# A change to a kernel

A Trainium2 kernel in Tile. Each change is traced through the code before it is run; then its result is given, and at the end why.

## The inputs

From the reference program:

~~~python
D_MODEL = 1024
BATCH = 1
SEQ = 2048
DEPTH = 1
D_PLE = 256
A_HEADS = 4
A_DK = 128
A_DV = 128
A_WIDTH = A_HEADS * A_DK
B_HEADS = 8
B_DH = 64
B_WIDTH = B_HEADS * B_DH
D_MIX = A_WIDTH + B_WIDTH
IN_WIDTHS = (A_WIDTH, A_WIDTH, A_HEADS * A_DV, A_HEADS * A_DV,
             B_WIDTH, B_WIDTH, B_WIDTH, B_WIDTH)
D_IN = sum(IN_WIDTHS)
CHUNK = 64
Q_BLOCK = 128
EPS = 1e-6
kernel_name = "hymba_hgrn2_stickbreaking_trunk"
_first_inputs = setup_inputs
_narrow_inputs = setup_inputs
_drawn_inputs = setup_inputs
def setup_inputs(seed: int = 0) -> dict:
    key = jax.random.key(seed)
    ks = jax.random.split(key, 14)
    f32 = jnp.float32
    nrm = lambda k, shape, s: jax.random.normal(k, shape, f32) * s
    return {
        "x": nrm(ks[0], (BATCH, SEQ, D_MODEL), 1.0),
        "p": nrm(ks[1], (DEPTH, BATCH, SEQ, D_PLE), 1.0),
        "norm_mix": 1.0 + nrm(ks[2], (DEPTH, D_MODEL), 0.02),
        "w_in": nrm(ks[3], (DEPTH, D_MODEL, D_IN), D_MODEL ** -0.5),
        "a_out_norm": 1.0 + nrm(ks[4], (DEPTH, A_HEADS * A_DV), 0.02),
        "b_out_norm": 1.0 + nrm(ks[5], (DEPTH, B_WIDTH), 0.02),
        "w_out": nrm(ks[6], (DEPTH, D_MIX, D_MODEL), 0.5 * D_MIX ** -0.5),
        "lb_logits": nrm(ks[7], (DEPTH, A_WIDTH), 0.1),
        "ple_gate_norm": 1.0 + nrm(ks[8], (DEPTH, D_MODEL), 0.02),
        "w_ple_gate": nrm(ks[9], (DEPTH, D_MODEL, D_MODEL), D_MODEL ** -0.5),
        "w_ple_proj": nrm(ks[10], (DEPTH, D_PLE, D_MODEL), D_PLE ** -0.5),
        "ple_post_norm": 1.0 + nrm(ks[11], (DEPTH, D_MODEL), 0.02),
        "final_norm": 1.0 + nrm(ks[12], (D_MODEL,), 0.02),
    }
def setup_inputs(seed=0):
    import zlib
    import numpy as np
    out = dict(_first_inputs(seed))
    spreads = {}
    factors = {}
    for name, (base, spread) in spreads.items():
        noise = np.random.default_rng([zlib.crc32(name.encode()), seed]).standard_normal(out[name].shape)
        drawn = base * np.exp(spread * noise) if base else spread * noise
        out[name] = __import__('jax').numpy.asarray(drawn.astype(out[name].dtype))
    for name, factor in factors.items():
        out[name] = (out[name] * factor).astype(out[name].dtype)
    return out
def setup_inputs(seed=0):
    out = dict(_narrow_inputs(seed))
    wider = {'norm_mix': 7.94,
     'a_out_norm': 12.0,
     'b_out_norm': 12.0,
     'ple_gate_norm': 12.0,
     'ple_post_norm': 6.91,
     'final_norm': 3.25}
    for name, times in wider.items():
        mean = out[name].mean()
        out[name] = (mean + times * (out[name] - mean)).astype(out[name].dtype)
    return out
def setup_inputs(seed=0):
    import zlib
    import numpy as np
    out = dict(_drawn_inputs(seed))
    spreads = {}
    factors = {}
    for name, (base, spread) in spreads.items():
        noise = np.random.default_rng([zlib.crc32(name.encode()), seed]).standard_normal(out[name].shape)
        drawn = base * np.exp(spread * noise) if base else spread * noise
        out[name] = __import__('jax').numpy.asarray(drawn.astype(out[name].dtype))
    for name, factor in factors.items():
        out[name] = (out[name] * factor).astype(out[name].dtype)
    return out
~~~

## The kernel

This version passes the check below. Parts that the changes do not touch are left out, as marked.

~~~python
from contextlib import ExitStack
import concourse.bass as bass
import concourse.tile as tile
from concourse import mybir
from concourse.masks import make_identity
from concourse._compat import with_exitstack
F32 = mybir.dt.float32
F16 = mybir.dt.float16
I32 = mybir.dt.int32
AF = mybir.ActivationFunctionType
ALU = mybir.AluOpType
PSUM = bass.MemoryType.PSUM
DRAM = bass.MemoryType.DRAM
P = 128
D = 1024
KD = D // P
CH = 512
EPS = 1e-6
NLEV = 7
WIN = 3
SX, SW, SY, SQ, SK, SV, SKB, SQF, SS, SA, SH, SP = 6, 4, 1, 1, 1, 2, 8, 2, 0, 10, 0, 1
def p2(e):
    return float(2.0 ** e)
# ... lines 24 to 30 left out
):
    nc = tc.nc
    S = x_nat.shape[0]
    NB = S // P
    NC = S // CH
    CB = CH // P
    W1 = WIN * P + 1
    AX = mybir.AxisListType.X
    cst = ctx.enter_context(tc.tile_pool(name="cst", bufs=1))
    xpool = ctx.enter_context(tc.tile_pool(name="xpool", bufs=1))
    wpool = ctx.enter_context(tc.tile_pool(name="wpool", bufs=2))
    kv = ctx.enter_context(tc.tile_pool(name="kv", bufs=1))
    wk = ctx.enter_context(tc.tile_pool(name="wk", bufs=1))
    dram = ctx.enter_context(tc.tile_pool(name="dram", bufs=1, space=DRAM))
    ps_pj = ctx.enter_context(tc.tile_pool(name="ps_pj", bufs=2, space=PSUM))
    ps_a = ctx.enter_context(tc.tile_pool(name="ps_a", bufs=4, space=PSUM))
    ps_o = ctx.enter_context(tc.tile_pool(name="ps_o", bufs=1, space=PSUM))
    ps_t = ctx.enter_context(tc.tile_pool(name="ps_t", bufs=1, space=PSUM))
    def b2(name, shape=(P, CH), dt=F32):
        return wk.tile(list(shape), dt, name=name, tag="b2", bufs=12)
    def e3(name, shape):
        return wk.tile(list(shape), F32, name=name, tag="e3", bufs=6)
    def s1(name, shape=(P, CH)):
        return wk.tile(list(shape), F16, name=name, tag="s1", bufs=22)
    def raw(name, shape=(P, CH)):
        return wk.tile(list(shape), F32, name=name, tag="raw", bufs=6)
    def pa(name, shape=(P, CH)):
        return ps_a.tile(list(shape), F32, name=name, tag="a")
    def split(hi, lo, src, scale):
        nc.scalar.activation(hi, src, AF.Copy, scale=scale)
        nc.vector.scalar_tensor_tensor(lo, src, scale, hi, op0=ALU.mult, op1=ALU.subtract)
    def rsqrt(ss, n, scale, eps, post=1.0):
        v = wk.tile([P, n], F32, name="rs_v", tag=f"rs_v{n}", bufs=2)
        y = wk.tile([P, n], F32, name="rs_y", tag=f"rs_y{n}", bufs=4)
        t = wk.tile([P, n], F32, name="rs_t", tag=f"rs_t{n}", bufs=2)
        nc.vector.tensor_scalar(v, ss, scale, eps, op0=ALU.mult, op1=ALU.add)
        nc.vector.tensor_scalar(t.bitcast(I32), v.bitcast(I32), 1, None, op0=ALU.arith_shift_right)
        nc.vector.tensor_scalar(y.bitcast(I32), t.bitcast(I32), -1, 0x5F3759DF, op0=ALU.mult, op1=ALU.add)
        for it in range(3):
            nc.vector.tensor_tensor(t, y, y, op=ALU.mult)
            nc.vector.scalar_tensor_tensor(t, t, -0.5, v, op0=ALU.mult, op1=ALU.mult)
            nc.vector.scalar_tensor_tensor(y, t, 1.5, y, op0=ALU.add, op1=ALU.mult)
        if post != 1.0:
            nc.vector.tensor_scalar(y, y, post, None, op0=ALU.mult)
        return y
    def small(name, n, bufs=4):
        return wk.tile([P, n], F32, name=name, tag=name, bufs=bufs)
    ident = cst.tile([P, P], F32, name="ident")
    make_identity(nc, ident)
    ones = cst.tile([P, P], F32, name="ones")
    nc.gpsimd.memset(ones, p2(SX))
    gm = cst.tile([P, KD], F32, name="gm")
    gy = cst.tile([P, KD], F32, name="gy")
    gg = cst.tile([P, KD], F32, name="gg")
    for t, src in ((gm, g_mix), (gy, g_y), (gg, g_gate)):
        nc.scalar.dma_start(t, src)
        nc.gpsimd.tensor_scalar(t, t, p2(SW), None, op0=ALU.mult)
    lb = cst.tile([P, 4], F32, name="lb")
    nc.scalar.dma_start(lb, lb_l)
    oml = cst.tile([P, 4], F32, name="oml")
    flag = cst.tile([P, 2], F32, name="flag")
    nc.gpsimd.memset(flag, 0.0)
    dt_ = lambda name, shape, dt=F16: dram.tile(shape, dt, name=name)
    yh_d, yl_d = dt_("yh_d", [NC, P, KD, CH]), dt_("yl_d", [NC, P, KD, CH])
    qh_d, ql_d = dt_("qh_d", [4, P, S]), dt_("ql_d", [4, P, S])
    kh_d, kl_d = dt_("kh_d", [4, P, S]), dt_("kl_d", [4, P, S])
    vh_d, vl_d = dt_("vh_d", [4, P, NB, P]), dt_("vl_d", [4, P, NB, P])
    gs_d = dt_("gs_d", [4, P, S], F32)
    class Weights:
        def __init__(self, src, gain, pool, tags):
            self.src, self.gain = src, gain
            self.h = pool.tile([P, KD, CH], F16, name="wh", tag=tags[0])
            self.l = pool.tile([P, KD, CH], F16, name="wl", tag=tags[1])
            self.r = {}
        def load(self, k):
            self.r[k] = raw("wr")
            nc.sync.dma_start(self.r[k], self.src[:, k, :])
        def split(self, k):
            g = self.gain[:, k : k + 1]
            nc.scalar.activation(self.h[:, k, :], self.r[k], AF.Copy, scale=g)
            nc.vector.scalar_tensor_tensor(self.l[:, k, :], self.r[k], g, self.h[:, k, :], op0=ALU.mult, op1=ALU.subtract)
        def prepare(self, ks):
            for k in ks:
                self.load(k)
                self.split(k)
    groups = []
    for i in range(4):
        groups += [("B", i), ("A", i)]
    order = [(g, c) for g in range(8) for c in reversed(range(NC))]
    ws = {}
    def w_new(n):
        if n < 9:
            ws[n] = Weights(w_in[n], gm, wpool, ("wh", "wl")) if n < 8 else Weights(w_out[0], gy, wpool, ("wh", "wl"))
        else:
            src, gain = {9: (w_out[1], gy), 10: (w_gate[0], gg), 11: (w_gate[1], gg)}[n]
# ... lines 126 to 161 stand in the diff
    nc.scalar.activation(sm, sm, AF.Exp)
    nc.vector.reciprocal(tot, sm)
    nc.vector.tensor_tensor(sm, sm, tot, op=ALU.mult)
    nc.vector.tensor_tensor(oml, sm, sm, op=ALU.subtract)
    nc.vector.tensor_scalar(oml, oml, -1.0, 1.0, op0=ALU.mult, op1=ALU.add)
    masks = cst.tile([P, NLEV, 64], F32, name="masks")
    nc.gpsimd.memset(masks, 1.0)
    for lv in range(NLEV):
        B = 1 << lv
        nb = 64 // B
        m = masks[:, lv, :] if nb == 1 else masks[:, lv, :].rearrange("p (n b) -> p n b", b=B)
        pat = lambda v: [[0, B]] if nb == 1 else [[v, nb], [0, B]]
        nc.gpsimd.affine_select(m, m, pat(-2 * B), ALU.is_ge, 0.0, base=-B, channel_multiplier=1)
        nc.gpsimd.affine_select(m, m, pat(2 * B), ALU.is_ge, 0.0, base=2 * B - 1, channel_multiplier=-1)
    reset = cst.tile([P, 2, W1], F32, name="reset")
    nc.gpsimd.memset(reset, 0.0)
    for hd in range(2):
        nc.gpsimd.tensor_copy(reset[:, hd, 1 : P + 1], ident)
    UN = p2(-SX - SW)
    def passes(w, c):
# ... lines 182 to 203 stand in the diff
        nc.sync.dma_start(yl_d[c, :, eg, :], yl)
    def gate_silu(gs, ps, half):
        sg = wk.tile([P, 2, P], F32, name="sg", tag="sg", bufs=2)
# ... lines 207 to 234 stand in the diff
        for t in kp[0]:
# ... lines 236 to 372 stand in the diff
            if n_ == WIN:
                fl = lambda t: t.rearrange("p h w -> p (h w)")
                nc.vector.tensor_tensor_scan(fl(pr_), fl(f), fl(reset), 0.0, op0=ALU.mult, op1=ALU.max)
            else:
# ... lines 377 to 460 stand in the diff
            junk = s1("junk")
# ... lines 462 to 494 stand in the diff
        for half in range(2):
            ot = b2("ot")
            nc.vector.scalar_tensor_tensor(ot, h[half], rf, gfin[:, hss[half]], op0=ALU.mult, op1=ALU.mult)
            nc.sync.dma_start(out[rows, hss[half]], ot)
    def p_parts(src, w):
        parts = []
        for k in range(2):
            ptr, hi, lo = raw("ptr", (P, w)), s1("ph", (P, w)), s1("pl", (P, w))
            nc.sync.dma_start(ptr, src(k))
# ... lines 504 to 523 stand in the diff
    nc.tensor.matmul(fps, ones[:, 0:1], ind, start=True, stop=True)
    fsum = small("fsum", 1, 1)
    nc.vector.tensor_reduce(fsum[0:1], fps, axis=AX, op=ALU.add)
    fint = wk.tile([1, 1], I32, name="fint")
    nc.vector.tensor_scalar(fint, fsum[0:1], 0.0, None, op0=ALU.is_gt)
    far = nc.values_load(fint[0:1, 0:1], min_val=0, max_val=1)
    def full_rows(rs, gkv, gyt, cc, bb):
        r0 = cc * CH + bb * P
        rows = bass.ds(r0, P)
        yh, yl = gyt[:, :, 0:P], gyt[:, :, P : 2 * P]
        part = lambda t, ks: t[bass.ds(cc, 1), :, ks, bass.ds(bb * P, P)].rearrange("o p k t -> (o p) k t")
        nc.sync.dma_start(yh[:, 0:4, :], part(yh_d, slice(0, 4)))
        nc.sync.dma_start(yl[:, 0:4, :], part(yl_d, slice(0, 4)))
        nc.vector.memset(rs, 0.0)
        nc.vector.tensor_copy(rs[:, rows], ident)
        for pr in range(4):
            q = [s1("gq", (P, P)) for i in range(2)]
            kk = [t[:, 0:S] for t in gkv]
            vv = [t[:, S : 2 * S].rearrange("p (b c) -> p b c", c=P) for t in gkv]
            gsb = b2("ggs", (P, P))
            for t, src in zip(q, (qh_d, ql_d)):
                nc.sync.dma_start(t, src[pr, :, rows])
            for t, src in zip(kk + vv, (kh_d, kl_d, vh_d, vl_d)):
                nc.sync.dma_start(t, src[pr])
            nc.sync.dma_start(gsb, gs_d[pr, :, rows])
            op = ps_o.tile([P, 2, 64], F32, name="gop", tag="o")
            for hd in range(2):
                rr = slice(64 * hd, 64 * hd + 64)
                carry = None
                for m in range(NC):
                    ms = slice(m * CH, (m + 1) * CH)
                    z = pa("gz")
                    for n, (a, b2_) in enumerate(((q[0], kk[0]), (q[0], kk[1]), (q[1], kk[0]))):
                        nc.tensor.matmul(z, a[rr, :], b2_[rr, ms], start=n == 0, stop=n == 2)
                    f, sg = b2("gf"), b2("gsg")
                    nc.scalar.activation(f, z, AF.Sigmoid, scale=-ZS)
                    nc.scalar.activation(sg, z, AF.Sigmoid, scale=ZS)
                    new = e3("gpr", (P, CH + 1))
                    if m == 0:
                        nc.vector.memset(new[:, 0:1], 0.0)
                    else:
                        nc.vector.tensor_copy(new[:, 0:1], carry[:, CH : CH + 1])
                    carry = new
                    nc.vector.tensor_tensor_scan(carry[:, 1:], f, rs[:, ms], carry[:, 0:1], op0=ALU.mult, op1=ALU.max)
                    nc.vector.tensor_tensor(sg, sg, carry[:, 0:CH], op=ALU.mult)
                    at = pa("gat", (P, CB, P))
                    for j in range(CB):
                        nc.tensor.transpose(at[:, j, :], sg[:, j * P : (j + 1) * P], ident)
                    ath, atl = s1("gath", (P, CB, P)), s1("gatl", (P, CB, P))
                    split(ath, atl, at, p2(SA))
                    for j in range(CB):
                        s_ = m * CB + j
                        vs = [v[:, s_, rr] for v in vv]
                        for n, (a, b2_) in enumerate(((ath, vs[0]), (ath, vs[1]), (atl, vs[0]))):
# ... lines 578 to 580 left out
            ss = small("gss", 2, 1)
# ... lines 582 to 587 left out
            tp = ps_t.tile([P, P], F32, name="gtp", tag="t")
            nc.tensor.transpose(tp, y.rearrange("p h d -> p (h d)"), ident)
            split(yh[:, 4 + pr, :], yl[:, 4 + pr, :], tp, p2(SY))
        pp = p_parts(lambda k: p_t[bass.ds(cc, 1), :, k, bass.ds(bb * P, P)].rearrange("o p t -> (o p) t"), P)
# ... lines 592 to 599 left out
def lay_out(x, p, norm_mix, w_in, a_out_norm, b_out_norm, w_out, lb_logits,
# ... lines 601 to 603 left out
    S = x.shape[1]
    xr = x[0][::-1]
    pr = p[0, 0][::-1]
    tt = lambda a: c_(a.reshape(S // CH, CH, -1, P).transpose(0, 3, 2, 1))
    wt = lambda w: c_(w.reshape(-1, P, w.shape[1]).transpose(1, 0, 2))
    col = lambda g: c_(g.reshape(-1, P).T)
    w = w_in[0]
    aq, af, ai, ag, bq, bk, bv, bg = (w[:, i * 512 : (i + 1) * 512] for i in range(8))
    gr = []
    for i in range(4):
        s = slice(i * P, (i + 1) * P)
        for parts in ((bq, bk, bv, bg), (af, aq, ai, ag)):
# ... lines 616 to 624 left out
def kernel(**inputs):
# ... lines 626 to 630 left out
    args = [nc.dram_tensor(n, a.shape, mybir.dt.from_np(a.dtype), kind="ExternalInput").ap() for n, a in arrays.items()]
    S = arrays["x_nat"].shape[0]
    args.append(nc.dram_tensor("out", (S, D), F32, kind="ExternalOutput").ap())
# ... lines 634 to 637 left out
~~~

## The check

Each version is built for the chip and then run in the instruction-level simulator with its race detector on. The run must end, and the outputs must be finite and agree with the reference within bounds. A version can fail by a data race, a semaphore race, a deadlock, NaN or inf, wrong values, a read of memory that it has not written, or a refusal by the build. The simulator fills memory that was never written with NaN and refuses most reads of bytes that still belong to an earlier tile. Tile gives a tile its slot at its first write; tiles of one tag take their slots in the order in which the code first writes them, while other ready work may be reordered; a deadlock over slots is found when the kernel is built. The race detector takes semaphore waits and drains, with what follows from them, as order. Queue order serves between TensorE's matmuls and transposes, except in the row-tile case below; on another engine it does not order a compute instruction's write after an earlier compute instruction's read, whatever the distance. It also counts as data races, when nothing orders them, two engines on one PSUM bank and 32-partition quadrant, reads included; two matmuls from different row tiles of one tiling mode into one bank and quadrant; and two Pool instructions in which different Q7 cores both read or both write the same 16 partitions, the cores being counted from each operand's start partition. A wait on an engine's compute instruction covers its earlier compute instructions. Most reads of SBUF or PSUM bytes last written under another tensor's name are refused, padding included.

## Change 1, to the kernel above

~~~diff
--- before.py
+++ after.py
@@ -126,36 +126,84 @@
             c = NC - 1 - (n - 9)
             tags = (f"xh{c}", f"xl{c}") if c >= 1 else (f"xe{n}h", f"xe{n}l")
             ws[n] = Weights(src, gain, xpool, tags)
+    clock = [0.0]
+    def mm(out_, lhsT, rhs, start, stop):
+        nc.tensor.matmul(out_, lhsT, rhs, start=start, stop=stop)
+        clock[0] += rhs.free_size() / 2400.0 + 0.003
+    def mm3(out_, pairs):
+        for n, (x_, y_) in enumerate(pairs):
+            mm(out_, x_, y_, n == 0, n == len(pairs) - 1)
+    def tr(out_, in_):
+        nc.tensor.transpose(out_, in_, ident)
+        clock[0] += 0.109
+    class Task:
+        def __init__(self, gen, after=0.0):
+            self.gen, self.ready = gen, clock[0] + after
+    tasks = []
+    def spawn(gen, after=0.0):
+        tasks.append(Task(gen, after))
+    def step_tasks():
+        for t in tasks:
+            if t.ready <= clock[0]:
+                try:
+                    t.ready = clock[0] + next(t.gen)
+                    t.ready = max(t.ready, clock[0])
+                except StopIteration:
+                    tasks.remove(t)
+                return True
+        return False
+    def run(stream):
+        for _ in stream:
+            while step_tasks():
+                pass
+    def drain():
+        while tasks:
+            if not step_tasks():
+                clock[0] = min(t.ready for t in tasks)
     xh, xl = {}, {}
     def prep_x(c, extra=None):
         ss = small("ssx", CB, 2)
         hs_ = small("ssx2", 2 * CB, 2)
+        xt = {}
+        def load_t(k):
+            if k < KD:
+                xt[k] = raw("xt")
+                nc.sync.dma_start(xt[k], x_t[c, :, k, :])
         for b in range(CB):
             for hf in range(2):
                 xn = raw("xn")
                 nc.sync.dma_start(xn, x_nat[c * CH + b * P : c * CH + (b + 1) * P, hf * CH : (hf + 1) * CH])
                 junk = s1("junk")
                 nc.scalar.activation(junk, xn, AF.Square, accum_out=hs_[:, 2 * b + hf : 2 * b + hf + 1])
+            yield 0.5
+        load_t(0)
+        load_t(1)
         nc.vector.tensor_reduce(ss, hs_.rearrange("p (b h) -> p b h", h=2), axis=AX, op=ALU.add)
         r = rsqrt(ss, CB, 1.0 / D, EPS)
-        bc = pa("bc")
+        dgs = []
         for b in range(CB):
             dg = wk.tile([P, P], F32, name="dg", tag="dg", bufs=2)
             nc.vector.tensor_scalar(dg, ident, r[:, b : b + 1], None, op0=ALU.mult)
+            if b == 0:
+                yield 3.0
+                bc = pa("bc")
             nc.tensor.matmul(bc[:, b * P : (b + 1) * P], ones, dg, start=True, stop=True)
+        bcs = b2("bcs")
+        nc.scalar.copy(bcs, bc)
         xh[c] = xpool.tile([P, KD, CH], F16, name="xh", tag=f"xh{c}")
         xl[c] = xpool.tile([P, KD, CH], F16, name="xl", tag=f"xl{c}")
         for k in range(KD):
-            xt = raw("xt")
-            nc.sync.dma_start(xt, x_t[c, :, k, :])
+            load_t(k + 2)
             if extra is not None:
                 extra(k)
             xs = b2("xs")
-            nc.vector.tensor_tensor(xs, xt, bc, op=ALU.mult)
+            nc.vector.tensor_tensor(xs, xt[k], bcs, op=ALU.mult)
             nc.scalar.copy(xh[c][:, k, :], xs)
             (nc.gpsimd if k % 2 else nc.vector).tensor_tensor(xl[c][:, k, :], xs, xh[c][:, k, :], op=ALU.subtract)
+            yield 1.2
     w_new(0)
-    prep_x(NC - 1, lambda k: ws[0].prepare([k]))
+    for _ in prep_x(NC - 1, lambda k: ws[0].prepare([k])):
+        pass
     sm = cst.tile([P, 4], F32, name="sm")
     tot = cst.tile([P, 4], F32, name="tot")
     nc.vector.tensor_tensor(sm, lb, lb, op=ALU.subtract)
@@ -182,22 +230,27 @@
         for k in range(KD):
             for a, b in ((w.h, xh[c]), (w.h, xl[c]), (w.l, xh[c])):
                 yield k, a, b
-    def proj_t(w, c, col):
-        ps = ps_pj.tile([P, CH], F32, name="pj", tag="pj")
+    def proj_t(w, c, cols, res):
+        pss = [ps_pj.tile([P, CH], F32, name="pj", tag="pj") for _ in cols]
         for n, (k, a, b) in enumerate(passes(w, c)):
-            nc.tensor.matmul(ps, a[:, k, col : col + P], b[:, k, :], start=n == 0, stop=n == 3 * KD - 1)
-        return ps
-    def proj_n(w, c, half):
+            for ps, col in zip(pss, cols):
+                mm(ps, a[:, k, col : col + P], b[:, k, :], n == 0, n == 3 * KD - 1)
+            if n % 3 == 2:
+                yield
+        res.extend(pss)
+    def proj_n(w, c, half, res):
         ps = ps_pj.tile([P, 2, 256], F32, name="pj", tag="pj")
         for i in range(2):
             b0 = (half * 2 + i) * P
             for n, (k, a, b) in enumerate(passes(w, c)):
-                nc.tensor.matmul(ps[:, i, :], b[:, k, b0 : b0 + P], a[:, k, 256:512], start=n == 0, stop=n == 3 * KD - 1)
-        return ps
+                mm(ps[:, i, :], b[:, k, b0 : b0 + P], a[:, k, 256:512], n == 0, n == 3 * KD - 1)
+                if n % 6 == 5:
+                    yield
+        res.append(ps)
     def y_out(y, eg, c):
         tp = ps_t.tile([P, CH], F32, name="tp", tag="t")
         for b in range(CB):
-            nc.tensor.transpose(tp[:, b * P : (b + 1) * P], y[:, b, :], ident)
+            tr(tp[:, b * P : (b + 1) * P], y[:, b, :])
         yh, yl = s1("yh"), s1("yl")
         split(yh, yl, tp, p2(SY))
         nc.sync.dma_start(yh_d[c, :, eg, :], yh)
@@ -207,28 +260,73 @@
         nc.scalar.activation(sg, ps[:, :, P:256], AF.Sigmoid, scale=UN)
         nc.vector.scalar_tensor_tensor(gs[:, 2 * half : 2 * half + 2, :], ps[:, :, P:256], UN, sg, op0=ALU.mult, op1=ALU.mult)
     pending = {}
-    def proj_A(g, h, c):
+    kvt = {}
+    def two_tiles(u, w, c, use):
+        if u == 0:
+            res = []
+            yield from proj_t(w, c, [0, P], res)
+            for i in range(2):
+                use(i, res[i])
+        else:
+            for i in range(2):
+                res = []
+                yield from proj_t(w, c, [i * P], res)
+                use(i, res[0])
+    def proj_A(u, g, h, c):
         w = ws[g]
-        ps = proj_t(w, c, 0)
-        k_, f_ = b2("k_"), b2("f_")
-        nc.scalar.activation(k_, ps, AF.Sigmoid, scale=-UN)
-        nc.vector.tensor_scalar(k_, k_, oml[:, h : h + 1], None, op0=ALU.mult)
-        nc.vector.tensor_scalar(f_, k_, -1.0, 1.0, op0=ALU.mult, op1=ALU.add)
-        ps = proj_t(w, c, P)
-        q_, sq = b2("q_"), b2("sq")
-        nc.scalar.activation(sq, ps, AF.Sigmoid, scale=UN)
-        nc.vector.scalar_tensor_tensor(q_, ps, UN, sq, op0=ALU.mult, op1=ALU.mult)
+        k_, f_, q_ = b2("k_"), b2("f_"), b2("q_")
+        def use(i, ps):
+            if i == 0:
+                nc.scalar.activation(k_, ps, AF.Sigmoid, scale=-UN)
+                nc.vector.tensor_scalar(k_, k_, oml[:, h : h + 1], None, op0=ALU.mult)
+                nc.vector.tensor_scalar(f_, k_, -1.0, 1.0, op0=ALU.mult, op1=ALU.add)
+            else:
+                sq = b2("sq")
+                nc.scalar.activation(sq, ps, AF.Sigmoid, scale=UN)
+                nc.vector.scalar_tensor_tensor(q_, ps, UN, sq, op0=ALU.mult, op1=ALU.mult)
+        yield from two_tiles(u, w, c, use)
         vh, vl = s1("vh", (P, CB, P)), s1("vl", (P, CB, P))
         gs = b2("gs", (P, CB, P))
-        for half in range(2):
-            ps = proj_n(w, c, half)
+        spawn(mix_A(h, c, k_, f_, q_, vh, vl, gs), 1.0)
+        for half in range(2):
+            res = []
+            yield from proj_n(w, c, half, res)
             s2 = slice(2 * half, 2 * half + 2)
-            split(vh[:, s2, :], vl[:, s2, :], ps[:, :, 0:P], UN * p2(SV))
-            gate_silu(gs, ps, half)
-        pending[(g, c)] = (k_, f_, q_, vh, vl, gs)
+            split(vh[:, s2, :], vl[:, s2, :], res[0][:, :, 0:P], UN * p2(SV))
+            gate_silu(gs, res[0], half)
+    def proj_B(u, g, pr, c):
+        w = ws[g]
+        if c == NC - 1:
+            t = [kv.tile([P, KD * CH], F16, name="bkv", tag=f"bkv{i}") for i in range(2)]
+            kvt["k"] = [a[:, 0:S] for a in t]
+            kvt["v"] = [a[:, S : 2 * S].rearrange("p (b d) -> p b d", d=P) for a in t]
+        kt = dict(kvt)
+        cs = slice(c * CH, (c + 1) * CH)
+        qh, ql = s1("bqh"), s1("bql")
+        def use(i, ps):
+            if i == 0:
+                split(qh, ql, ps, UN * p2(SQ))
+            else:
+                split(kt["k"][0][:, cs], kt["k"][1][:, cs], ps, UN * p2(SK))
+        yield from two_tiles(u, w, c, use)
+        gs = b2("gs", (P, CB, P))
+        spawn(mix_B(pr, c, qh, ql, kt, gs), 1.5)
+        for half in range(2):
+            res = []
+            yield from proj_n(w, c, half, res)
+            s2 = slice(c * CB + 2 * half, c * CB + 2 * half + 2)
+            split(kt["v"][0][:, s2, :], kt["v"][1][:, s2, :], res[0][:, :, 0:P], UN * p2(SV))
+            gate_silu(gs, res[0], half)
+        nc.sync.dma_start(qh_d[pr, :, cs], qh)
+        nc.sync.dma_start(ql_d[pr, :, cs], ql)
+        nc.sync.dma_start(gs_d[pr, :, cs], gs.rearrange("p b d -> p (b d)"))
+        if c == 0:
+            nc.sync.dma_start(kh_d[pr], kt["k"][0])
+            nc.sync.dma_start(kl_d[pr], kt["k"][1])
+            nc.sync.dma_start(vh_d[pr], kt["v"][0])
+            nc.sync.dma_start(vl_d[pr], kt["v"][1])
     state = {}
-    def mix_A(g, h, c):
-        k_, f_, q_, vh, vl, gs = pending.pop((g, c))
+    def mix_A(h, c, k_, f_, q_, vh, vl, gs):
         sc = b2("sc", (P, CB, P))
         nc.gpsimd.memset(sc, 0.0)
         kp = [(s1("kp"), s1("kp")) for i in range(2)]
@@ -236,137 +334,119 @@
             nc.gpsimd.memset(t, 0.0)
         qh, ql = s1("qh"), s1("ql")
         split(qh, ql, q_, p2(SQF))
-        kh, kl = kp[1]
-        split(kh, kl, k_, p2(SKB))
+        split(kp[1][0], kp[1][1], k_, p2(SKB))
+        nc.gpsimd.tensor_tensor(q_, q_, f_, op=ALU.mult)
+        v4 = lambda t, B: t.rearrange("p (n h b) -> p n h b", h=2, b=B)
+        q3 = lambda t, B: t.rearrange("p (n b) -> p n b", b=B)
+        T = {0: f_}
+        qc = {}
+        def parts(lv):
+            B = 1 << lv
+            qc[lv] = s1("qch", (P, CH // 2)), s1("qcl", (P, CH // 2))
+            split(q3(qc[lv][0], B), q3(qc[lv][1], B), v4(q_, B)[:, :, 0, :], p2(SQF))
+            if lv > 0:
+                kh, kl = kp[(lv + 1) % 2]
+                split(v4(kh, B)[:, :, 1, :], v4(kl, B)[:, :, 1, :], v4(k_, B)[:, :, 1, :], p2(SKB))
+        def update(lv):
+            B = 1 << lv
+            nb = CH // (2 * B)
+            T2 = T[lv].rearrange("p (n h) -> p n h", h=2)
+            bcast = lambda i: T2[:, :, i : i + 1].broadcast_to([P, nb, B])
+            nc.vector.tensor_tensor(v4(q_, B)[:, :, 0, :], v4(q_, B)[:, :, 0, :], bcast(1), op=ALU.mult)
+            nc.gpsimd.tensor_tensor(v4(k_, B)[:, :, 1, :], v4(k_, B)[:, :, 1, :], bcast(0), op=ALU.mult)
+            T[lv + 1] = wk.tile([P, nb], F32, name="Tn", tag=f"T{lv}")
+            nc.vector.tensor_tensor(T[lv + 1], T2[:, :, 0], T2[:, :, 1], op=ALU.mult)
+        yield 1.5
         dps = pa("dps", (P, CB, P))
         for b in range(CB):
-            s1_ = slice(b * P, (b + 1) * P)
-            for n, (a, bb) in enumerate(((kh, qh), (kh, ql), (kl, qh))):
-                nc.tensor.matmul(dps[:, b, :], a[:, s1_], bb[:, s1_], start=n == 0, stop=n == 2)
+            r_ = slice(b * P, (b + 1) * P)
+            kh, kl = kp[1]
+            mm3(dps[:, b, :], [(kh[:, r_], qh[:, r_]), (kh[:, r_], ql[:, r_]), (kl[:, r_], qh[:, r_])])
         nc.vector.copy_predicated(sc, ident.bitcast(I32).unsqueeze(1).broadcast_to([P, CB, P]), dps)
-        nc.gpsimd.tensor_tensor(q_, q_, f_, op=ALU.mult)
-        T = f_
+        parts(0)
+        update(0)
+        yield 1.5
         for lv in range(NLEV):
             B = 1 << lv
-            nb = CH // (2 * B)
-            v4 = lambda t: t.rearrange("p (n h b) -> p n h b", h=2, b=B)
-            q3 = lambda t: t.rearrange("p (n b) -> p n b", b=B)
-            qch, qcl = s1("qch", (P, CH // 2)), s1("qcl", (P, CH // 2))
-            split(q3(qch), q3(qcl), v4(q_)[:, :, 0, :], p2(SQF))
             kh, kl = kp[(lv + 1) % 2]
-            if lv > 0:
-                split(v4(kh)[:, :, 1, :], v4(kl)[:, :, 1, :], v4(k_)[:, :, 1, :], p2(SKB))
+            qch, qcl = qc.pop(lv)
             lps = pa("lps", (P, CB, 64))
             for b in range(CB):
-                s1_ = slice(b * P, (b + 1) * P)
+                r_ = slice(b * P, (b + 1) * P)
                 s2 = slice(b * 64, (b + 1) * 64)
-                for n, (a, bb) in enumerate(((kh, qch), (kh, qcl), (kl, qch))):
-                    nc.tensor.matmul(lps[:, b, :], a[:, s1_], bb[:, s2], start=n == 0, stop=n == 2)
+                mm3(lps[:, b, :], [(kh[:, r_], qch[:, s2]), (kh[:, r_], qcl[:, s2]), (kl[:, r_], qch[:, s2])])
             dst = sc.rearrange("p c (n h b) -> p c n h b", h=2, b=B)[:, :, :, 0, :]
-            msk = masks[:, lv, :].bitcast(I32).rearrange("p (n b) -> p n b", b=B)
+            msk = masks[:, lv, :].bitcast(I32)
             if lv == 0:
-                nc.vector.copy_predicated(
-                    dst[:, :, :, 0], masks[:, lv, :].bitcast(I32).unsqueeze(1).broadcast_to([P, CB, 64]), lps)
+                nc.vector.copy_predicated(dst[:, :, :, 0], msk.unsqueeze(1).broadcast_to([P, CB, 64]), lps)
             elif B == 64:
-                nc.vector.copy_predicated(
-                    dst[:, :, 0, :], masks[:, lv, :].bitcast(I32).unsqueeze(1).broadcast_to([P, CB, 64]), lps)
+                nc.vector.copy_predicated(dst[:, :, 0, :], msk.unsqueeze(1).broadcast_to([P, CB, 64]), lps)
             else:
                 for b in range(CB):
-                    nc.vector.copy_predicated(dst[:, b], msk, lps[:, b].rearrange("p (n b) -> p n b", b=B))
-            T2 = T.rearrange("p (n h) -> p n h", h=2)
-            bcast = lambda i: T2[:, :, i : i + 1].broadcast_to([P, nb, B])
-            nc.vector.tensor_tensor(v4(q_)[:, :, 0, :], v4(q_)[:, :, 0, :], bcast(1), op=ALU.mult)
-            nc.gpsimd.tensor_tensor(v4(k_)[:, :, 1, :], v4(k_)[:, :, 1, :], bcast(0), op=ALU.mult)
-            Tn = wk.tile([P, nb], F32, name="Tn", tag=f"T{lv}")
-            nc.vector.tensor_tensor(Tn, T2[:, :, 0], T2[:, :, 1], op=ALU.mult)
-            T = Tn
+                    nc.vector.copy_predicated(dst[:, b], q3(msk, B), q3(lps[:, b], B))
+            if lv + 1 < NLEV:
+                parts(lv + 1)
+                update(lv + 1)
+            yield 1.8
         qh, ql = s1("qh"), s1("ql")
         split(qh, ql, q_, p2(SQF))
         sch, scl = s1("sch", (P, CB, P)), s1("scl", (P, CB, P))
         split(sch, scl, sc, p2(SS - SQF - SKB))
         kt = pa("kt", (P, CB, P))
         for b in range(CB):
-            nc.tensor.transpose(kt[:, b, :], k_[:, b * P : (b + 1) * P], ident)
+            tr(kt[:, b, :], k_[:, b * P : (b + 1) * P])
         kth, ktl = s1("kth", (P, CB, P)), s1("ktl", (P, CB, P))
         split(kth, ktl, kt, p2(SKB))
+        yield 1.8
+        sp = ps_t.tile([P, CB, P], F32, name="sp", tag="t")
+        for b in reversed(range(CB)):
+            mm3(sp[:, b, :], [(kth[:, b, :], vh[:, b, :]), (kth[:, b, :], vl[:, b, :]), (ktl[:, b, :], vh[:, b, :])])
         op = ps_o.tile([P, CB, P], F32, name="op", tag="o")
         first = c == NC - 1
         if first:
             state[h] = wk.tile([P, P], F32, name="st_")
         st_ = state[h]
+        ss = small("ssA", CB)
         for b in reversed(range(CB)):
-            s1_ = slice(b * P, (b + 1) * P)
+            r_ = slice(b * P, (b + 1) * P)
             start_ = first and b == CB - 1
-            mm = [(sch[:, b, :], vh[:, b, :]), (sch[:, b, :], vl[:, b, :]), (scl[:, b, :], vh[:, b, :])]
-            if not start_:
+            pairs = [(sch[:, b, :], vh[:, b, :]), (sch[:, b, :], vl[:, b, :]), (scl[:, b, :], vh[:, b, :])]
+            if start_:
+                nc.vector.tensor_copy(st_, sp[:, b, :])
+            else:
                 sh = wk.tile([P, P], F16, name="sh", bufs=2)
                 sl = wk.tile([P, P], F16, name="sl", bufs=2)
                 split(sh, sl, st_, p2(SS - SQF - SKB))
-                mm += [(qh[:, s1_], sh), (qh[:, s1_], sl), (ql[:, s1_], sh)]
-            for n, (a, bb) in enumerate(mm):
-                nc.tensor.matmul(op[:, b, :], a, bb, start=n == 0, stop=n == len(mm) - 1)
-            sp = ps_t.tile([P, P], F32, name="sp", tag="t")
-            for n, (a, bb) in enumerate(((kth, vh), (kth, vl), (ktl, vh))):
-                nc.tensor.matmul(sp, a[:, b, :], bb[:, b, :], start=n == 0, stop=n == 2)
-            if start_:
-                nc.vector.tensor_copy(st_, sp)
-            else:
-                nc.vector.scalar_tensor_tensor(st_, st_, T[:, b : b + 1], sp, op0=ALU.mult, op1=ALU.add)
-        ss = small("ssA", CB)
-        for b in range(CB):
+                pairs += [(qh[:, r_], sh), (qh[:, r_], sl), (ql[:, r_], sh)]
+                nc.vector.scalar_tensor_tensor(st_, st_, T[NLEV][:, b : b + 1], sp[:, b, :], op0=ALU.mult, op1=ALU.add)
+                yield 1.2
+            mm3(op[:, b, :], pairs)
             junk = s1("junkA", (P, P))
             nc.scalar.activation(junk, op[:, b, :], AF.Square, accum_out=ss[:, b : b + 1])
         r = rsqrt(ss, CB, 1.0 / P, EPS * p2(2 * (SS + SV)))
         y = b2("y", (P, CB, P))
         for b in range(CB):
             nc.vector.scalar_tensor_tensor(y[:, b, :], op[:, b, :], r[:, b : b + 1], gs[:, b, :], op0=ALU.mult, op1=ALU.mult)
+        yield 5.0
         y_out(y, h, c)
-    kvt = {}
-    def proj_B(g, pr, c):
-        w = ws[g]
-        if c == NC - 1:
-            t = [kv.tile([P, KD * CH], F16, name="bkv", tag=f"bkv{i}") for i in range(2)]
-            kvt["k"] = [a[:, 0:S] for a in t]
-            kvt["v"] = [a[:, S : 2 * S].rearrange("p (b d) -> p b d", d=P) for a in t]
-        ps = proj_t(w, c, 0)
-        qh, ql = s1("bqh"), s1("bql")
-        split(qh, ql, ps, UN * p2(SQ))
-        ps = proj_t(w, c, P)
-        cs = slice(c * CH, (c + 1) * CH)
-        split(kvt["k"][0][:, cs], kvt["k"][1][:, cs], ps, UN * p2(SK))
-        gs = b2("gs", (P, CB, P))
-        for half in range(2):
-            ps = proj_n(w, c, half)
-            s2 = slice(c * CB + 2 * half, c * CB + 2 * half + 2)
-            split(kvt["v"][0][:, s2, :], kvt["v"][1][:, s2, :], ps[:, :, 0:P], UN * p2(SV))
-            gate_silu(gs, ps, half)
-        nc.sync.dma_start(qh_d[pr, :, cs], qh)
-        nc.sync.dma_start(ql_d[pr, :, cs], ql)
-        nc.sync.dma_start(gs_d[pr, :, cs], gs.rearrange("p b d -> p (b d)"))
-        if c == 0:
-            nc.sync.dma_start(kh_d[pr], kvt["k"][0])
-            nc.sync.dma_start(kl_d[pr], kvt["k"][1])
-            nc.sync.dma_start(vh_d[pr], kvt["v"][0])
-            nc.sync.dma_start(vl_d[pr], kvt["v"][1])
-        pending[(g, c)] = (qh, ql, dict(kvt), gs)
+        done(h, c)
     ZS = p2(-SQ - SK) / 8.0
-    def mix_B(g, pr, c):
-        qh, ql, kt, gs = pending.pop((g, c))
-        kh, kl = kt["k"]
+    def mix_B(pr, c, qh, ql, kt, gs):
         op = ps_o.tile([P, CB, 2, 64], F32, name="op", tag="o")
-        for b in reversed(range(CB)):
+        left = [CB]
+        def block(b):
             bg = c * CB + b
             n_ = min(WIN, NB - bg)
             w_ = n_ * P
             win = slice(bg * P, bg * P + w_)
             s1_ = slice(b * P, (b + 1) * P)
+            kh, kl = kt["k"]
             sg, f = e3("sgB", (P, 2, WIN * P)), e3("fB", (P, 2, W1))
             nc.gpsimd.memset(f[:, :, 0:1], 0.0)
             for hd in range(2):
                 rr = slice(64 * hd, 64 * hd + 64)
                 z = pa("z")
-                for n, (a, bb) in enumerate(((qh, kh), (qh, kl), (ql, kh))):
-                    nc.tensor.matmul(z[:, :w_], a[rr, s1_], bb[rr, win], start=n == 0, stop=n == 2)
+                mm3(z[:, :w_], [(a[rr, s1_], bb[rr, win]) for a, bb in ((qh, kh), (qh, kl), (ql, kh))])
                 nc.scalar.activation(f[:, hd, 1 : 1 + w_], z[:, :w_], AF.Sigmoid, scale=-ZS)
                 nc.scalar.activation(sg[:, hd, :w_], z[:, :w_], AF.Sigmoid, scale=ZS)
             pr_ = e3("prB", (P, 2, W1))
@@ -377,84 +457,68 @@
                 for hd in range(2):
                     nc.vector.tensor_tensor_scan(
                         pr_[:, hd, : w_ + 1], f[:, hd, : w_ + 1], reset[:, hd, : w_ + 1], 0.0, op0=ALU.mult, op1=ALU.max)
+            nc.gpsimd.tensor_tensor(sg[:, :, :w_], sg[:, :, :w_], pr_[:, :, :w_], op=ALU.mult)
             if bg + WIN < NB:
                 nc.gpsimd.tensor_tensor(flag, flag, pr_[:, :, WIN * P], op=ALU.add)
-            nc.gpsimd.tensor_tensor(sg[:, :, :w_], sg[:, :, :w_], pr_[:, :, :w_], op=ALU.mult)
+            yield 5.5
+            ats = []
             for hd in range(2):
                 at = pa("at", (P, WIN, P))
                 for j in range(n_):
-                    nc.tensor.transpose(at[:, j, :], sg[:, hd, j * P : (j + 1) * P], ident)
+                    tr(at[:, j, :], sg[:, hd, j * P : (j + 1) * P])
                 ath, atl = s1("ath", (P, WIN, P)), s1("atl", (P, WIN, P))
                 split(ath[:, :n_, :], atl[:, :n_, :], at[:, :n_, :], p2(SA))
-                mm = []
+                ats.append((ath, atl))
+            yield 2.0
+            for hd, (ath, atl) in enumerate(ats):
+                pairs = []
                 for j in range(n_):
                     vh, vl = (t[:, bg + j, 64 * hd : 64 * hd + 64] for t in kt["v"])
-                    mm += [(ath[:, j, :], vh), (ath[:, j, :], vl), (atl[:, j, :], vh)]
-                for n, (a, bb) in enumerate(mm):
-                    nc.tensor.matmul(op[:, b, hd, :], a, bb, start=n == 0, stop=n == len(mm) - 1)
-        sqt = b2("sqt", (P, CB * 2, 64))
-        op8 = op.rearrange("p b h d -> p (b h) d")
-        nc.scalar.activation(sqt, op8, AF.Square)
-        ss = small("ssB", CB * 2)
-        nc.vector.tensor_reduce(ss, sqt, axis=AX, op=ALU.add)
-        r = rsqrt(ss, CB * 2, 1.0 / 64, EPS * p2(2 * (SA + SV)))
-        gr = b2("gr", (P, CB * 2, 64))
-        nc.gpsimd.tensor_tensor(gr, gs.rearrange("p b (h d) -> p (b h) d", h=2), r.unsqueeze(2).broadcast_to([P, CB * 2, 64]), op=ALU.mult)
-        y = b2("y", (P, CB, P))
-        nc.vector.tensor_tensor(y.rearrange("p b (h d) -> p (b h) d", h=2), op8, gr, op=ALU.mult)
-        y_out(y, 4 + pr, c)
-    def proj(u):
-        g, c = order[u]
-        kind, i = groups[g]
-        (proj_A if kind == "A" else proj_B)(g, i, c)
-    def mixer(u):
-        g, c = order[u]
-        kind, i = groups[g]
-        (mix_A if kind == "A" else mix_B)(g, i, c)
-    last = len(order) - 1
-    for u, (g, c) in enumerate(order):
-        i0 = NC - 1 - c
-        if c == NC - 1:
-            w_new(g + 1)
-        if g == 0 and c > 0:
-            prep_x(c - 1)
-        if u:
-            mixer(u - 1)
-        proj(u)
-        ws[g + 1].prepare(range(KD * i0 // NC, KD * (i0 + 1) // NC))
-        if g == 7 and i0 < 3 and c > 0:
-            w_new(9 + i0)
-            ws[9 + i0].prepare(range(KD))
-    for n in range(9, 12):
-        if n not in ws:
-            w_new(n)
-            ws[n].prepare(range(KD))
-    mixer(last)
-    gw = wpool.tile([P, 2, D], F32, name="gw", tag="wh")
-    nc.sync.dma_start(gw[:, 0, :], g_post.broadcast_to([P, D]))
-    nc.sync.dma_start(gw[:, 1, :], g_fin.broadcast_to([P, D]))
-    gpost, gfin = gw[:, 0, :], gw[:, 1, :]
-    wp = wpool.tile([P, 2, 2, D], F16, name="wp", tag="wl")
-    wph, wpl = wp[:, 0], wp[:, 1]
-    for k in range(2):
-        for hf in range(2):
-            hs = slice(hf * CH, (hf + 1) * CH)
-            wpr = raw("wpr")
-            nc.sync.dma_start(wpr, w_ple[:, k, hs])
-            split(wph[:, k, hs], wpl[:, k, hs], wpr, p2(SW))
-    def nat_proj(pool, tag, lh, ll, nk, w):
-        res = []
+                    pairs += [(ath[:, j, :], vh), (ath[:, j, :], vl), (atl[:, j, :], vh)]
+                mm3(op[:, b, hd, :], pairs)
+            left[0] -= 1
+            if left[0] == 0:
+                spawn(finish())
+        def finish():
+            sqt = b2("sqt", (P, CB * 2, 64))
+            op8 = op.rearrange("p b h d -> p (b h) d")
+            nc.scalar.activation(sqt, op8, AF.Square)
+            ss = small("ssB", CB * 2)
+            nc.vector.tensor_reduce(ss, sqt, axis=AX, op=ALU.add)
+            r = rsqrt(ss, CB * 2, 1.0 / 64, EPS * p2(2 * (SA + SV)))
+            gr = b2("gr", (P, CB * 2, 64))
+            nc.gpsimd.tensor_tensor(gr, gs.rearrange("p b (h d) -> p (b h) d", h=2), r.unsqueeze(2).broadcast_to([P, CB * 2, 64]), op=ALU.mult)
+            y = b2("y", (P, CB, P))
+            nc.vector.tensor_tensor(y.rearrange("p b (h d) -> p (b h) d", h=2), op8, gr, op=ALU.mult)
+            yield 7.0
+            y_out(y, 4 + pr, c)
+            done(4 + pr, c)
+        for b in reversed(range(CB)):
+            spawn(block(b))
+            yield 5.5
+    hss = [slice(0, CH), slice(CH, D)]
+    fin = {}
+    yt = {}
+    def done(eg, c):
+        if eg != groups[7][1] + (4 if groups[7][0] == "B" else 0):
+            return
+        n = NC - 1 - c
+        pool, tags = ((kv, ("bkv0", "bkv1")), (xpool, ("xh0", "xl0")))[n % 2]
+        if n < 2:
+            yt[c] = [pool.tile([P, KD, CH], F16, name="fy", tag=t) for t in tags]
+        else:
+            yt[c] = yt[c + 2]
+    def nat_proj(pool, tag, lh, ll, nk, w, res):
         for half in range(2):
             ps = pool.tile([P, CH], F32, name="np", tag=tag)
             n = 0
             for k in range(nk):
                 wh_, wl_ = w(half, k)
                 for a, bb in ((lh(k), wh_), (lh(k), wl_), (ll(k), wh_)):
-                    nc.tensor.matmul(ps, a, bb, start=n == 0, stop=n == 3 * nk - 1)
+                    mm(ps, a, bb, n == 0, n == 3 * nk - 1)
                     n += 1
+                yield
             res.append(ps)
-        return res
-    hss = [slice(0, CH), slice(CH, D)]
     def row_rsqrt(srcs, scale, eps, post=1.0):
         s2, s_ = small("ss2", 2), small("ss1", 1)
         for half in range(2):
@@ -462,33 +526,41 @@
             nc.scalar.activation(junk, srcs[half], AF.Square, accum_out=s2[:, half : half + 1])
         nc.vector.tensor_tensor(s_, s2[:, 0:1], s2[:, 1:2], op=ALU.add)
         return rsqrt(s_, 1, scale, eps, post)
-    def final_block(yh, yl, ph, pl, rows):
-        ops_ = nat_proj(ps_pj, "pj", yh, yl, KD, lambda half, k: (ws[8 + half].h[:, k, :], ws[8 + half].l[:, k, :]))
-        h = []
-        for half in range(2):
-            xn = raw("xn_f")
-            nc.sync.dma_start(xn, x_nat[rows, hss[half]])
+    def final_out(st, yh, yl, ph, pl, rows):
+        xn = []
+        for half in range(2):
+            xn.append(raw("xn_f"))
+            nc.sync.dma_start(xn[half], x_nat[rows, hss[half]])
+        ops_ = []
+        yield from nat_proj(ps_pj, "pj", yh, yl, KD, lambda half, k: (ws[8 + half].h[:, k, :], ws[8 + half].l[:, k, :]), ops_)
+        h = st["h"] = []
+        for half in range(2):
             h.append(b2("h_f"))
-            nc.vector.scalar_tensor_tensor(h[half], ops_[half], p2(-SY - SW), xn, op0=ALU.mult, op1=ALU.add)
-        rg = row_rsqrt(h, 1.0 / D, EPS, post=p2(-SH - SW))
-        ht = []
+            nc.vector.scalar_tensor_tensor(h[half], ops_[half], p2(-SY - SW), xn[half], op0=ALU.mult, op1=ALU.add)
+        st["rg"] = row_rsqrt(h, 1.0 / D, EPS, post=p2(-SH - SW))
+        pps = []
+        yield from nat_proj(ps_a, "a", ph, pl, 2, lambda half, k: (wph[:, k, hss[half]], wpl[:, k, hss[half]]), pps)
+        rp = row_rsqrt(pps, 1.0 / D, EPS * p2(2 * (SP + SW)))
+        st["pe"] = []
+        for half in range(2):
+            st["pe"].append(e3("pe", (P, CH)))
+            nc.vector.scalar_tensor_tensor(st["pe"][half], pps[half], rp, gpost[:, hss[half]], op0=ALU.mult, op1=ALU.mult)
+    def final_tr(st):
+        ht = st["ht"] = []
         for half in range(2):
             tp = pa("htp", (P, 4, P))
             for j in range(4):
-                nc.tensor.transpose(tp[:, j, :], h[half][:, j * P : (j + 1) * P], ident)
+                tr(tp[:, j, :], st["h"][half][:, j * P : (j + 1) * P])
             ht.append((s1("hth", (P, 4, P)), s1("htl", (P, 4, P))))
             split(ht[half][0], ht[half][1], tp, p2(SH))
-        pps = nat_proj(ps_a, "a", ph, pl, 2, lambda half, k: (wph[:, k, hss[half]], wpl[:, k, hss[half]]))
-        rp = row_rsqrt(pps, 1.0 / D, EPS * p2(2 * (SP + SW)))
-        pe = []
-        for half in range(2):
-            pe.append(e3("pe", (P, CH)))
-            nc.vector.scalar_tensor_tensor(pe[half], pps[half], rp, gpost[:, hss[half]], op0=ALU.mult, op1=ALU.mult)
-        gps = nat_proj(ps_a, "a", lambda k: ht[k // 4][0][:, k % 4, :], lambda k: ht[k // 4][1][:, k % 4, :], KD,
-                       lambda half, k: (ws[10 + half].h[:, k, :], ws[10 + half].l[:, k, :]))
+    def final_gate(st, rows):
+        ht, h, pe = st["ht"], st["h"], st["pe"]
+        gps = []
+        yield from nat_proj(ps_a, "a", lambda k: ht[k // 4][0][:, k % 4, :], lambda k: ht[k // 4][1][:, k % 4, :], KD,
+                            lambda half, k: (ws[10 + half].h[:, k, :], ws[10 + half].l[:, k, :]), gps)
         for half in range(2):
             gt = e3("gt", (P, CH))
-            nc.scalar.activation(gt, gps[half], AF.Sigmoid, scale=rg)
+            nc.scalar.activation(gt, gps[half], AF.Sigmoid, scale=st["rg"])
             nc.gpsimd.tensor_tensor(pe[half], gt, pe[half], op=ALU.mult)
             nc.vector.tensor_tensor(h[half], h[half], pe[half], op=ALU.add)
         rf = row_rsqrt(h, 1.0 / D, EPS)
@@ -504,20 +576,79 @@
             split(hi, lo, ptr, p2(SP))
             parts.append((hi, lo))
         return parts
-    yt = []
-    for i in range(2):
-        pool, tags = ((kv, ("bkv0", "bkv1")), (xpool, ("xh0", "xl0")))[i]
-        yt.append([pool.tile([P, KD, CH], F16, name="fy", tag=t) for t in tags])
-    for n, c in enumerate(reversed(range(NC))):
-        yh, yl = yt[n % 2]
+    def prepare_task(n):
+        w = ws[n]
+        w.load(0)
+        w.load(1)
+        for k in range(KD):
+            if k + 2 < KD:
+                w.load(k + 2)
+            w.split(k)
+            yield 2.0
+    late = {}
+    def late_weights():
+        gw = wpool.tile([P, 2, D], F32, name="gw", tag="wh")
+        nc.sync.dma_start(gw[:, 0, :], g_post.broadcast_to([P, D]))
+        nc.sync.dma_start(gw[:, 1, :], g_fin.broadcast_to([P, D]))
+        wp = wpool.tile([P, 2, 2, D], F16, name="wp", tag="wl")
+        for k in range(2):
+            for hf in range(2):
+                hs = slice(hf * CH, (hf + 1) * CH)
+                wpr = raw("wpr")
+                nc.sync.dma_start(wpr, w_ple[:, k, hs])
+                split(wp[:, 0, k, hs], wp[:, 1, k, hs], wpr, p2(SW))
+        return gw[:, 0, :], gw[:, 1, :], wp[:, 0], wp[:, 1]
+    def weight_piece(n, ks):
+        for k in ks:
+            ws[n].load(k)
+            yield 2.5
+            ws[n].split(k)
+    for u, (g, c) in enumerate(order):
+        i0 = NC - 1 - c
+        if c == NC - 1:
+            w_new(g + 1)
+        if g == 0 and c > 0:
+            spawn(prep_x(c - 1), 0.0)
+        spawn(weight_piece(g + 1, range(KD * i0 // NC, KD * (i0 + 1) // NC)), 3.0)
+        kind, i = groups[g]
+        run((proj_A if kind == "A" else proj_B)(u, g, i, c))
+        if g == 7 and i0 < 3 and c > 0:
+            w_new(9 + i0)
+            spawn(prepare_task(9 + i0), 0.5)
+    for n in range(9, 12):
+        if n not in ws:
+            w_new(n)
+            for _ in prepare_task(n):
+                pass
+    gpost, gfin, wph, wpl = late_weights()
+    prev = None
+    for c in reversed(range(NC)):
+        while c not in yt:
+            if not step_tasks():
+                clock[0] = min(t.ready for t in tasks)
+        yh, yl = yt[c]
         nc.sync.dma_start(yh, yh_d[c])
         nc.sync.dma_start(yl, yl_d[c])
         pp = p_parts(lambda k: p_t[c, :, k, :], CH)
         for b in reversed(range(CB)):
-            bg = c * CB + b
             sl = slice(b * P, (b + 1) * P)
-            final_block(lambda k: yh[:, k, sl], lambda k: yl[:, k, sl],
-                        lambda k: pp[k][0][:, sl], lambda k: pp[k][1][:, sl], slice(bg * P, (bg + 1) * P))
+            rows = slice((c * CB + b) * P, (c * CB + b + 1) * P)
+            st = {}
+            run(final_out(st, lambda k: yh[:, k, sl], lambda k: yl[:, k, sl],
+                          lambda k: pp[k][0][:, sl], lambda k: pp[k][1][:, sl], rows))
+            if prev is not None:
+                run(final_gate(*prev))
+            final_tr(st)
+            prev = (st, rows)
+    drain()
+    run(final_gate(*prev))
+    def final_block(yh, yl, ph, pl, rows):
+        st = {}
+        for _ in final_out(st, yh, yl, ph, pl, rows):
+            pass
+        final_tr(st)
+        for _ in final_gate(st, rows):
+            pass
     ind = small("ind", 2, 1)
     nc.vector.tensor_scalar(ind, flag, 0.0, None, op0=ALU.is_gt)
     fps = ps_t.tile([1, 2], F32, name="fps", tag="t")
~~~

### Trace

1. The diff, hunk by hunk.
 - A virtual `clock`, `mm`/`mm3`/`tr`, and generator tasks (`spawn`, `step_tasks`, `run`, `drain`). They fix the program order in which instructions are written.
 - `prep_x` becomes a generator. It adds `bcs` (tag b2) and prefetches `xt` (tag raw).
 - `proj_t`/`proj_n` yield. `proj_t` may hold both `pj` buffers.
 - `proj_A`/`proj_B` spawn the mixers before `proj_n` runs.
 - `mix_A` is split by yields. `sp` becomes a [P,CB,P] PSUM tile, tag t.
 - `mix_B` is split into `block(b)` tasks and `finish`, with `op` in tag o (one buffer).
 - The final stage is pipelined through `final_out`, `final_tr`, `final_gate`, `yt` and `late_weights`.

2. Sizes. S = 2048, so NC = 4, NB = 16, CB = 4. `groups[0]` is ("B", 0), so u = 0 is `proj_B(0, 0, 0, 3)`. There c = NC - 1 = 3, and fresh `bkv0`/`bkv1` tiles are made in pool `kv`.

3. `prep_x` for c = 3 is exhausted by `for _ in prep_x(...)`. `load_t(0)`, `load_t(1)` come first, then `load_t(k + 2)` each trip. At most three `xt` plus one `wr` are live in six raw slots, so this part has no slot cycle. `bcs` is written by `nc.scalar.copy(bcs, bc)` before the first multiply. That is legal: the Trainium skill's PSUM page lets ScalarE read PSUM. This closes.

4. PSUM space: `pj` 2 banks, `a` 4, `o` 1, `t` 1, eight in all. The new `sp` is 4*128*4 = 2048 bytes, exactly one bank. The four groups inside it are closed one after another on disjoint columns, so a later start does not disturb an open partial sum. This closes.

5. The v data of a B unit has to be written before a block reads it. `proj_B` does `spawn(mix_B(pr, c, qh, ql, kt, gs), 1.5)` and only then loops `for half in range(2)`. Half 0 ends with a split into `kt["v"][..][:, s2, :]` with s2 = 12:14; half 1 ends with s2 = 14:16. Does a block read index 14 or 15 before the half 1 split is written in the code? The clock decides, so it is run by hand.

6. The stream's cost. In `proj_n` the rhs is `a[:, k, 256:512]`, free size 256, so one `mm` adds 256/2400 + 0.003 = 0.1097. Each i has 24 passes and yields after every 6, giving 4 yields per i, 8 per half, 16 in all. Each yield advances the clock 0.658. The whole stream adds 10.53, and the half 1 split comes only after yield 16.

7. The tasks' times, counted from the spawn of `mix_B` at 0.
 - `mix_B` is ready at 1.5. Yields fall at 0.66, 1.32, 1.97, so it starts at 1.97 (yield 3). Its loop is `for b in reversed(range(CB))`, so it spawns `block(3)` and yields 5.5, ready again at 7.47.
 - `block(3)` runs in the same `step_tasks` sweep, at 1.97. bg = 3*4 + 3 = 15, n_ = min(3, 1) = 1, w_ = 128. Its two `mm3` add 6 * 0.0563 = 0.34, so the clock is 2.31. It does `yield 5.5`. In `clock[0] + next(t.gen)` the left operand is taken before the step, so ready = 1.97 + 5.5 = 7.47.
 - Eight more yields bring the clock to about 7.57 (yield 11). `mix_B` spawns `block(2)`. `block(3)` does two `tr`, adding 0.22, and `yield 2.0`, ready at about 9.57. `block(2)` adds 6 * 0.1097 = 0.66, clock about 8.45.
 - Yield 12 gives 9.11 and yield 13 gives 9.77, past 9.57. `block(3)` now runs its last part.

8. At that point 13 of 16 yields are past, and 8 belong to half 0. Written so far: `v` 12 and 13. `block(3)` runs `vh, vl = (t[:, bg + j, 64 * hd : 64 * hd + 64] for t in kt["v"])` with bg + j = 15 and issues matmuls on it. The half 1 split, which writes 14:16, is three yields and a statement later in the code.

9. Can other tasks slow this down enough? Any extra `mm` or `tr` by a task moves the clock forward without moving the stream, so the block becomes ready after fewer stream yields. At u = 0 the other tasks are `prep_x(2)`, whose matmul calls `nc.tensor.matmul` and adds nothing to the clock, and `weight_piece`, which adds nothing. The early read therefore stands under every such mixture. The sum 1.97 + 5.5 + 2.0 = 9.47 is already under 10.53 with no task cost counted.

10. Could Tile reorder the read behind the write? The programming layer tracks dependencies from the order in which accesses are traced. A read traced before the write gives a write-after-read edge, so the write is held behind the read. No wait sends the read after the split.

11. What the read meets. `kt["v"]` is the column range S:2S of `bkv0`/`bkv1`. The tile got its slot at the k split into `kt["k"][0][:, cs]`, so the slot itself exists. Pool `kv` holds nothing else, and u = 0 is its first use. Columns 2048 + 15*128 onward of both tiles have no writer yet, so the bytes were never written. In later B groups the same slot holds an earlier group's tile, so there the bytes would be another tile's.

12. Middle trip, c = 2, b = 3: bg = 11, n_ = 3, reads 11, 12, 13. 12 and 13 come from unit c = 3; 11 comes from half 1 of the present unit. The same early read can recur there.

13. `mix_A` against its v. It starts 1.0 after the spawn and reads `vh` at `sp` only after 1.5 + 1.5 + 7*1.8 + 1.8 = 17.4 of requested delays. Its own matmuls add to the clock without moving the stream, roughly 4 before `sp`, which still leaves about 14 of stream against 10.5. That read follows its writes.

14. `op` in tag o, one buffer. `finish` reads about 24 after its unit's spawn; the next B unit first writes `op` about 9 after its own spawn, at least 21 later. The order is write, read, next write, so no slot cycle shows. The rest of `mix_A` uses each `qc.pop(lv)` after `parts(lv)` wrote it.

15. Weighing. The read of `v` block 15 at u = 0 is fixed by Python's tracing order, so it occurs on every schedule and in the first B unit. NaN in the output would follow from it, with the unwritten read as the first event. The forecast is a read of memory never written.

Verdict before the run: it reads memory that it has not written, or goes out of bounds (chance of passing: 4 in 100).

### Result

The version read memory that it had not written, or went out of bounds.

~~~text
RuntimeError: Attempt to read data for sbuf tensor bkv_293 (id: 74) accessed memory that's uninitialized
~~~

## Trying a fix

Step 8 found this fault: bkv_293 is one of the fresh bkv tiles of u = 0, and block(3) reads its v block 15 before the half 1 split. Each block needs an explicit gate on its unit's v, since clock delays guarantee no such order.

~~~diff
--- before.py
+++ after.py
@@ -318,4 +318,5 @@
             split(kt["v"][0][:, s2, :], kt["v"][1][:, s2, :], res[0][:, :, 0:P], UN * p2(SV))
             gate_silu(gs, res[0], half)
+        kt["done"] = True
         nc.sync.dma_start(qh_d[pr, :, cs], qh)
         nc.sync.dma_start(ql_d[pr, :, cs], ql)
@@ -471,4 +472,6 @@
                 ats.append((ath, atl))
             yield 2.0
+            while "done" not in kt:
+                yield 0.7
             for hd, (ath, atl) in enumerate(ats):
                 pairs = []
~~~

Each unit has its own kt dictionary, so every v read is now traced after both of that unit's splits, and the mark is set before the stream ends, so the polling stops. A waiting block keeps four s1 tiles somewhat longer, out of 22, and writes op slightly later. The A mixer keeps the margin of step 13. Remaining risk is a slot cycle or another early access that this stop hid. Chance of passing: 77 in 100.

The patched version passed the check.

The run confirms that holding `block` back until `kt["done"]` is set removes the early read; on a chip the patched version was not run. The patch cures the fault: the mark follows both v splits. It gives up the overlap of a block's final matmuls with the last stretch of `proj_n`, but every block reads some v that the half 1 split writes, so those reads belong after that split anyway. `mix_A` still reads `vh`, `vl` and `gs` on delays alone; the run passed it without measuring that margin, and it is another place to gate. The later units' reads of what `prep_x` and `weight_piece` write rest on delays in the same way.

## Why change 1 failed

The deciding rule comes from the check: a version fails by reading memory that it has not written. Tile takes dependencies from traced order and makes the later write wait for the earlier read, so nothing rescues the read. Before the change, `mixer(u - 1)` was called only after the whole `proj` of that unit, which protected these lines.

On a chip. Wrong values are to be expected, since the code multiplies by SBUF bytes that it has not yet written; the failing version was not run there.

The trace in hindsight. Steps 7 and 8 decided it, and the recount agrees with them.

Step 14 is false in "`finish` reads about 24 after its unit's spawn": the requested delays alone are 1.5 + 3 × 5.5 + 5.5 + 2.0 = 25.5. Step 11 is false in "Pool `kv` holds nothing else": `done` also places `fy` tiles there under `bkv0` and `bkv1`, though later.

Step 13 counts only the mixer's own matmuls and leaves out other tasks' clock. The patched version passed with that path unchanged, so no early read of `vh` or `vl` stopped the check, but the delays still promise nothing. No second fault showed once the B blocks were gated. Whether step 12's read recurred before the patch was not tested apart. No step rested on left-out lines.

To carry over. When a consumer generator is spawned before its producer loop ends, replay the virtual clock yield by yield and check that each block is written in traced order before it is read. Delays give that order only for the costs that were replayed; a gate on the producer gives it for any costs.
